# A change to a kernel

A Trainium2 kernel in raw Bass. Each change is traced through the code before it is run; then its result is given, and at the end why.

## The inputs

From the reference program:

~~~python
D_MODEL = 1024
BATCH = 1
SEQ = 2048
DEPTH = 2
CHUNK = 64
MEM_LEN = 256
HEAD_DIM = 64
EPS = 1e-6
A_HEADS = 8
A_KV_HEADS = 2
A_WINDOW = 128
A_WIN_CHUNKS = A_WINDOW // CHUNK
B_HEADS = 8
SB_BLOCK = 128
C_HEADS = 16
C_KV_LATENT = 256
IDX_HEADS = 8
IDX_DIM = 64
C_TOPK_MAX = 256
C_BLOCK = 128
M_HEADS = 4
A_W = A_HEADS * HEAD_DIM
A_KVW = A_KV_HEADS * HEAD_DIM
B_W = B_HEADS * HEAD_DIM
C_W = C_HEADS * HEAD_DIM
M_W = M_HEADS * HEAD_DIM
EVEN_SPLITS = (A_W, A_KVW, A_KVW, A_W, B_W, B_W, B_W, B_W, M_W, M_W)
EVEN_IN = sum(EVEN_SPLITS)
EVEN_OUT = A_W + B_W + M_W
ODD_SPLITS = (C_W, C_KV_LATENT, IDX_HEADS * IDX_DIM, IDX_DIM, IDX_HEADS, C_W, M_W, M_W)
ODD_IN = sum(ODD_SPLITS)
ODD_OUT = C_W + M_W
N_EVEN = (DEPTH + 1) // 2
N_ODD = DEPTH // 2
kernel_name = 'hybrid_swa_stickbreak_dsa_memory_trunk'
_drawn_inputs = setup_inputs
def setup_inputs(seed: int = 0) -> dict:
    key = jax.random.key(seed)
    ks = jax.random.split(key, 20)
    def nrm(k, shape, scale):
        return jax.random.normal(k, shape, jnp.float32) * scale
    return {
        'x': nrm(ks[0], (BATCH, SEQ, D_MODEL), 1.0),
        'mem': nrm(ks[1], (BATCH, MEM_LEN, D_MODEL), 1.0),
        'e_norm': 1.0 + nrm(ks[2], (N_EVEN, D_MODEL), 0.02),
        'e_w_in': nrm(ks[3], (N_EVEN, D_MODEL, EVEN_IN), D_MODEL ** -0.5),
        'e_sinks': nrm(ks[4], (N_EVEN, A_HEADS), 0.5),
        'e_mem_norm': 1.0 + nrm(ks[5], (N_EVEN, D_MODEL), 0.02),
        'e_w_mem_kv': nrm(ks[6], (N_EVEN, D_MODEL, 2 * M_W), D_MODEL ** -0.5),
        'e_w_out': nrm(ks[7], (N_EVEN, EVEN_OUT, D_MODEL), EVEN_OUT ** -0.5),
        'o_norm': 1.0 + nrm(ks[8], (N_ODD, D_MODEL), 0.02),
        'o_w_in': nrm(ks[9], (N_ODD, D_MODEL, ODD_IN), D_MODEL ** -0.5),
        'o_kv_norm': 1.0 + nrm(ks[10], (N_ODD, C_KV_LATENT), 0.02),
        'o_w_uk': nrm(ks[11], (N_ODD, C_KV_LATENT, C_HEADS, HEAD_DIM), C_KV_LATENT ** -0.5),
        'o_w_uv': nrm(ks[12], (N_ODD, C_KV_LATENT, C_HEADS, HEAD_DIM), C_KV_LATENT ** -0.5),
        'o_mem_norm': 1.0 + nrm(ks[13], (N_ODD, D_MODEL), 0.02),
        'o_w_mem_kv': nrm(ks[14], (N_ODD, D_MODEL, 2 * M_W), D_MODEL ** -0.5),
        'o_w_out': nrm(ks[15], (N_ODD, ODD_OUT, D_MODEL), ODD_OUT ** -0.5),
        'final_norm': 1.0 + nrm(ks[16], (D_MODEL,), 0.02),
    }
def setup_inputs(seed=0):
    import zlib
    import numpy as np
    out = dict(_drawn_inputs(seed))
    spreads = {}
    factors = {'e_sinks': 3.945,
     'e_mem_norm': 5.96,
     'o_kv_norm': 8.0,
     'o_mem_norm': 8.0,
     'final_norm': 2.862}
    for name, (base, spread) in spreads.items():
        noise = np.random.default_rng([zlib.crc32(name.encode()), seed]).standard_normal(out[name].shape)
        drawn = base * np.exp(spread * noise) if base else spread * noise
        out[name] = __import__('jax').numpy.asarray(drawn.astype(out[name].dtype))
    for name, factor in factors.items():
        out[name] = (out[name] * factor).astype(out[name].dtype)
    return out
~~~

## The kernel

This version passes the check below. Parts that the changes do not touch are left out, as marked.

~~~python
from contextlib import ExitStack
import concourse.bass as bass
from concourse import mybir
F32 = mybir.dt.float32
BF16 = mybir.dt.bfloat16
F32R = mybir.dt.float32r
I32 = mybir.dt.int32
U32 = mybir.dt.uint32
U8 = mybir.dt.uint8
ALU = mybir.AluOpType
ACT = mybir.ActivationFunctionType
AX_X = mybir.AxisListType.X
P = 128
S = 2048
D = 1024
NT = S // P
HD = 64
EPS = 1e-6
MEM = 256
TOPK = 256
LAT = 256
A_HEADS, B_HEADS, C_HEADS, I_HEADS, M_HEADS = 8, 8, 16, 8, 4
SCALE = HD ** -0.5
IDX_SCALE = (HD ** -0.5) * (I_HEADS ** -0.5)
MASKED = -1.0e30
NEVER = -3.0e38
YW = 1280
BANK = 512
SIGN = 0x80000000
PIECE = 1024
PB = PIECE // P
GB = BANK // P
FM0 = {"qa": 0, "ka": 4, "qb": 5, "kb": 9, "qm": 13}
# ... lines 34 to 39 stand in the diff
    return [(a, min(w, n - a)) for a in range(0, n, w)]
class Scope:
    made = 0
    def __init__(self, nc):
        self.nc = nc
        self.ctx = ExitStack()
        Scope.made += 1
        self.tag = f"s{Scope.made}_"
        self.taken = []
    def __enter__(self):
        return self
    def __exit__(self, *e):
        if self.taken and e[0] is None:
            with self.nc.Block() as block:
                @block.sync
                def _(sp):
                    for s in self.taken:
                        sp.sem_clear(s)
        self.ctx.close()
    def close(self):
        self.__exit__(None, None, None)
    def sb(self, name, shape, dt=F32, side=None):
        return self.ctx.enter_context(self.nc.sbuf_tensor(self.tag + name, shape, dt, side=side))
    def ps(self, name, shape, dt=F32):
        return self.ctx.enter_context(self.nc.psum_tensor(self.tag + name, shape, dt))
    def sem(self, name):
        self.taken.append(self.ctx.enter_context(self.nc.semaphore(self.tag + name)))
        return self.taken[-1]
    def sems(self, name, n):
        return [self.sem(f"{name}{k}") for k in range(n)]
class Constants:
    pass
def distances(nc, out, W):
    with Scope(nc) as sc:
        ramp = sc.sb("ramp", [P, W], I32)
        ramp_made = sc.sem("ramp_made")
        floats_made = sc.sem("floats_made")
        with nc.Block() as block:
            @block.gpsimd
            def _(pool):
                nc.gpsimd.iota(ramp[:], pattern=[[-1, W]], base=W - P, channel_multiplier=1).then_inc(ramp_made, 1)
            @block.vector
            def _(dve):
                dve.wait_ge(ramp_made, 1)
                nc.vector.tensor_copy(out[:], ramp[:]).then_inc(floats_made, 1)
                dve.wait_ge(floats_made, 1)
                nc.vector.scalar_tensor_tensor(out=out[:], in0=out[:], scalar=-1.0, in1=out[:],
                                               op0=ALU.mult, op1=ALU.min)
def make_constants(nc, sc, e_sinks):
    c = Constants()
    c.ident = sc.sb("ident", [P, P])
    c.identb = sc.sb("identb", [P, P], BF16)
    c.causal = sc.sb("causal", [P, P], BF16)
    c.window = sc.sb("window", [P, 2 * P])
    c.zero_bias = sc.sb("zero_bias", [P, MEM])
    c.slope_a = sc.sb("slope_a", [P, A_HEADS])
    c.slope_c = sc.sb("slope_c", [P, C_HEADS])
    c.scale_m = sc.sb("scale_m", [P, M_HEADS])
    c.fm_scale0 = sc.sb("fm_scale0", [P, 16])
    c.fm_scale1 = sc.sb("fm_scale1", [P, 16])
    c.fm_one = sc.sb("fm_one", [P, 8])
    c.sink = sc.sb("sink", [P, A_HEADS])
    distances(nc, c.window, 2 * P)
    with Scope(nc) as st:
        cleared = st.sem("cleared")
        sinks_in = st.sem("sinks_in")
        with nc.Block() as block:
            @block.gpsimd
            def _(pool):
                for t in (c.ident, c.identb, c.causal):
# ... lines 110 to 140 left out
def norm_rows(nc, c, src, gain, T, W, dstT=None, out=None):
    nt, kt = T // P, W // P
    pairs = nt // 2
    TPB = 4
    with Scope(nc) as sc:
# ... lines 146 to 152 left out
        x_in = sc.sems("x_in", pairs)
# ... lines 154 to 164 left out
        with nc.Block() as block:
# ... lines 166 to 194 left out
                    nc.scalar.activation(rms[:, 2 * q:2 * q + 2], rms[:, 2 * q:2 * q + 2], ACT.Sqrt
                                         ).then_inc(root_made, 1)
                    if dstT is not None and q:
                        hi_part(2 * q - 2)
                        hi_part(2 * q - 1)
                if dstT is not None:
                    hi_part(nt - 2)
                    hi_part(nt - 1)
            @block.vector
            def _(dve):
                def mean(q):
                    dve.wait_ge(squared, 2 * q + 2)
                    nc.vector.tensor_scalar(rms[:, 2 * q:2 * q + 2], ss[:, 2 * q:2 * q + 2], 1.0 / W, EPS,
                                            ALU.mult, ALU.add).then_inc(mean_made, 1)
                def normalize(t):
                    nc.vector.scalar_tensor_tensor(out=x[:, t, :], in0=x[:, t, :], scalar=rstd[:, t:t + 1],
                                                   in1=g[:], op0=ALU.mult, op1=ALU.mult).then_inc(normed, 1)
                def low_part(t):
                    dve.wait_ge(hi_made, t + 1)
                    at = slice(t * P, (t + 1) * P)
                    nc.vector.tensor_tensor(dstT[1][:, :, at], tp[t % TPB][:, 0:W].rearrange("p (k t) -> p k t", k=kt),
                                            dstT[0][:, :, at].bitcast(F32), ALU.subtract).then_inc(evacuated, 1)
                mean(0)
                for q in range(pairs):
                    dve.wait_ge(root_made, q + 1)
                    nc.vector.reciprocal(rstd[:, 2 * q:2 * q + 2], rms[:, 2 * q:2 * q + 2]).then_inc(rstd_made, 1)
                    dve.wait_ge(rstd_made, q + 1)
                    if q == 0:
                        dve.wait_ge(g_in, 16)
                    normalize(2 * q)
                    if q + 1 < pairs:
                        mean(q + 1)
                    normalize(2 * q + 1)
                    if dstT is not None and q:
                        low_part(2 * q - 2)
                        low_part(2 * q - 1)
                if dstT is not None:
                    low_part(nt - 2)
                    low_part(nt - 1)
            if dstT is not None:
                @block.tensor
                def _(pe):
                    for t in range(nt):
                        pe.wait_ge(normed, t + 1)
                        if t >= TPB:
                            pe.wait_ge(evacuated, t - TPB + 1)
                        for j in range(kt):
                            last = nc.tensor.transpose(tp[t % TPB][:, j * P:(j + 1) * P],
                                                       x[:, t, j * P:(j + 1) * P], c.ident[:])
                        last.then_inc(turned, 1)
def in_pairs(eng, n, body):
    if n // 2 > 1:
        with eng.Fori(0, n // 2) as i:
            for k in range(2):
                body(i, k)
    elif n // 2 == 1:
        for k in range(2):
            body(0, k)
    if n % 2:
        body(n // 2, 0)
def split_matmuls(nc, out, sta, mov, last):
    n = len(sta)
    for j, ((sh, sl), (mh, ml)) in enumerate(zip(sta, mov)):
        nc.tensor.matmul(out, sh, mh, start=(j == 0), stop=False)
        nc.tensor.matmul(out, sh, ml, start=False, stop=False)
        ins = nc.tensor.matmul(out, sl, mh, start=False, stop=(j == n - 1))
    ins.then_inc(last, 1)
def project(nc, srcT, KT, T, w_fm, nfm, fm_scale, fm_out, tm_jobs, WW=2 * P, beside=None, fetch=(), fetched_from=0,
            between=None):
    gw = min(BANK, T)
# ... lines 265 to 270 stand in the diff
    def tokens(j, t0, n):
        return tuple(part[t0 // seg][:, j, t0 % seg:t0 % seg + n] for part in srcT)
    with Scope(nc) as sc:
        raw = sc.sb("w", [P, KT, WW])
        w = [raw[:, :, k * P:(k + 1) * P] for k in range(2)]
        wh = [sc.sb(f"wh{k}", [P, KT, WW], F32R) for k in range(2)]
        wl = [sc.sb(f"wl{k}", [P, KT, WW], F32R) for k in range(2)]
        parts = [sc.sb(f"parts{k}", [P, 2, gw], F32R) for k in range(4)]
        scale = sc.sb("scale", [P, 2])
        ready = sc.sb("ready", [P, 1])
        gate = sc.sb("gate", [P, 1])
        rows = [t[:].bitcast(F32) for t in parts]
        acc = [sc.ps(f"acc{k}", [P, BANK]) for k in range(4)]
        w_in = sc.sems("w_in", 2)
        wide_in = sc.sem("wide_in")
        set_up = sc.sem("set_up")
        w_hi = sc.sem("w_hi")
        w_split = sc.sem("w_split")
        summed = sc.sem("summed")
        used = sc.sem("used")
# ... lines 291 to 297 stand in the diff
        jobs = nfm + len(tm_jobs)
        with nc.Block() as block:
# ... lines 300 to 307 stand in the diff
                                 .rearrange("a p k m -> p (a k) m")).then_inc(w_in[k], 16)
                in_pairs(sp, nfm, step)
                for n, job in enumerate(tm_jobs):
                    x0 = 0
                    sp.wait_ge(w_split, nfm + n + 2)
                    for wd, _, width, _ in job:
                        sp.dma_start(raw[:, :, x0:x0 + width], wd.rearrange("(k p) n -> p k n", p=P)
                                     ).then_inc(wide_in, 16)
                        x0 += width
            def low_parts(i, k):
                for g in range(ng):
                    nc.gpsimd.wait_ge(raw_made, (i * 2 + k) * ng + g + 5)
                    b = (k * ng + g) % 4
                    nc.gpsimd.tensor_tensor(parts[b][:, 1, :], parts[b][:, 1, :].bitcast(F32),
                                            parts[b][:, 0, :].bitcast(F32), ALU.subtract).then_inc(lo_made, 1)
            def weights(eng, ops, low_parts):
                eng.sem_inc(used, 2)
                ops.memset(ready[:], 0.0).then_inc(set_up, 1)
                eng.wait_ge(set_up, 1)
                def split(m, k, src, arrived, count, width):
                    eng.wait_ge(used, m + 1)
                    eng.wait_ge(arrived, count)
                    ops.tensor_tensor(gate[:], ready[:], ready[:], ALU.add)
                    ops.tensor_copy(wh[k][:, :, 0:width], src).then_inc(w_hi, 1)
                    eng.wait_ge(w_hi, m + 1)
                    ops.tensor_tensor(wl[k][:, :, 0:width], src,
                                      wh[k][:, :, 0:width].bitcast(F32), ALU.subtract).then_inc(w_split, 1)
                def split_job(m):
                    if m < jobs:
                        width = widths[m - nfm]
                        split(m, m % 2, raw[:, :, 0:width], wide_in, pieces_by[m - nfm], width)
                def step(i, k):
                    low_parts(i, k)
                    split(i * 2 + k + 2, k, w[k], w_in[k], i * 16 + 32, P)
                for m in range(2):
                    split(m, m, w[m], w_in[m], 16, P)
                in_pairs(eng, nfm - 2, step)
                for n in range(nfm - 2, nfm):
                    low_parts(n // 2, n % 2)
                    split_job(n + 2)
                for m in range(nfm + 2, jobs):
                    split_job(m)
            if beside:
                @block.gpsimd
                def _(pool):
                    weights(pool, nc.gpsimd, low_parts)
                block.vector(beside)
            else:
                @block.gpsimd
                def _(pool):
                    in_pairs(pool, nfm, low_parts)
                @block.vector
                def _(dve):
                    weights(dve, nc.vector, lambda i, k: None)
# ... lines 362 to 377 stand in the diff
                                      [tokens(j, g * gw, gw) for j in range(KT)], summed)
                    pe.wait_ge(summed, (i * 2 + k) * ng + ng)
                    pe.sem_inc(used, 1)
                in_pairs(pe, nfm, step)
                freed = {(r // ng % 2 * ng + r % ng) % 4: r + 5 for r in range(ng * nfm)}
                for n, width in enumerate(widths):
                    m = nfm + n
                    pe.wait_ge(w_split, m + 3)
                    for t in range(nt):
                        r = n * nt + t
                        pe.wait_ge(rowed, r + 1)
                        if r in freed:
                            pe.wait_ge(raw_made, freed[r])
                        split_matmuls(nc, acc[r % 4][:, 0:width], [tokens(j, t * P, P) for j in range(KT)],
                                      [(wh[m % 2][:, j, 0:width], wl[m % 2][:, j, 0:width]) for j in range(KT)],
                                      summed)
                    pe.wait_ge(summed, ng * nfm + (n + 1) * nt)
                    pe.sem_inc(used, 1)
            @block.scalar
            def _(act):
                for k in range(4):
                    act.sem_inc(stored[k], 16)
                def store(i, k, g):
                    b = (k * ng + g) % 4
                    r = (i * 2 + k) * ng + g
                    act.wait_ge(lo_made, r + 1)
                    act.dma_start(fm_out[:, bass.ds((i * 2 + k) * P, P), g * gw:(g + 1) * gw].rearrange(
                        "n p t -> p n t"), parts[b][:].bitcast(F32)).then_inc(stored[b], 16)
                def step(i, k):
                    nc.scalar.copy(scale[:, k:k + 1], fm_scale[:, bass.ds(i * 2 + k, 1)]).then_inc(scale_set, 1)
                    act.wait_ge(scale_set, i * 2 + k + 1)
                    for g in range(ng):
                        b = (k * ng + g) % 4
                        act.wait_ge(stored[b], (i * 32 + k * 16 + 16) if ng == 4 else (i * 16 + 16))
                        act.wait_ge(summed, (i * 2 + k) * ng + g + 1)
                        nc.scalar.mul(parts[b][:, 0, :], acc[b][:, 0:gw], scale[:, k:k + 1])
                        nc.scalar.mul(parts[b][:, 1, :].bitcast(F32), acc[b][:, 0:gw], scale[:, k:k + 1]
                                      ).then_inc(raw_made, 1)
                        if g:
                            store(i, k, g - 1)
                    store(i, k, ng - 1)
                def step_between(i, k):
                    nc.scalar.copy(scale[:, k:k + 1], fm_scale[:, i * 2 + k:i * 2 + k + 1]).then_inc(scale_set, 1)
                    act.wait_ge(scale_set, i * 2 + k + 1)
                    for g in range(ng):
                        b = (k * ng + g) % 4
                        r = (i * 2 + k) * ng + g
                        act.wait_ge(stored[b], 16 * (r // 4) + 16)
                        act.wait_ge(summed, r + 1)
                        nc.scalar.mul(parts[b][:, 0, :], acc[b][:, 0:gw], scale[:, k:k + 1])
                        nc.scalar.mul(parts[b][:, 1, :].bitcast(F32), acc[b][:, 0:gw], scale[:, k:k + 1]
                                      ).then_inc(raw_made, 1)
# ... lines 430 to 435 stand in the diff
                    in_pairs(act, nfm, step)
                fm_uses = [len([r for r in range(nfm * ng) if (r // ng % 2 * ng + r % ng) % 4 == k]) for k in range(4)]
                for k in range(4):
                    act.wait_ge(stored[k], 16 * (fm_uses[k] + 1))
                sent = [0] * 4
                for n, job in enumerate(tm_jobs):
                    for t in range(nt):
                        r = n * nt + t
                        q = r // TG
                        if r % TG == 0 and sent[q % 4]:
                            act.wait_ge(rows_out[q % 4], sent[q % 4])
                        act.wait_ge(summed, ng * nfm + r + 1)
                        x0 = 0
                        for _, _, width, silu in job:
                            last = nc.scalar.activation(rows[q % 4][:, r % TG, x0:x0 + width],
                                                        acc[r % 4][:, x0:x0 + width], ACT.Silu if silu else ACT.Copy)
                            x0 += width
                        last.then_inc(rowed, 1)
                        if r % TG == TG - 1:
                            act.wait_ge(rowed, r + 5)
                            x0 = 0
                            for _, od, width, _ in job:
                                act.dma_start(od[(t - TG + 1) * P:(t + 1) * P, :].rearrange("(t p) n -> p t n", p=P),
                                              rows[q % 4][:, :, x0:x0 + width]).then_inc(rows_out[q % 4], 16)
                                x0 += width
                                sent[q % 4] += 16
                        if between:
                            between(act, ng * nfm + r)
                for k in range(4):
                    if sent[k]:
                        act.wait_ge(rows_out[k], sent[k])
class Unit:
    def __init__(self, j, hh, b, kbs):
        self.j, self.hh, self.b, self.kbs = j, hh, b, kbs
class Group:
    def __init__(self, ui, u, a, m, first, last):
        self.ui, self.u, self.a, self.m, self.first, self.last = ui, u, a, m, first, last
def groups_of(units, latest_first=False):
    out = []
    for ui, u in enumerate(units):
        parts = chunks(len(u.kbs), GB)
        u.first, u.ng = len(out), len(parts)
        for n, (a, m) in enumerate(reversed(parts) if latest_first else parts):
            out.append(Group(ui, u, a, m, n == 0, n == len(parts) - 1))
    return out
def shares(n, of_vector):
    who = ["v" if of_vector(k) else "s" for k in range(n)]
    return who, [who[:k + 1].count(who[k]) for k in range(n)], {w: who.count(w) for w in "vs"}
def load_head(sp, qs, kh, kl, q_rows, k_rows, arrived, nk):
    for n in range(2):
        half = slice(n * HD, (n + 1) * HD)
        sp.dma_start(qs[half, :].bitcast(F32), q_rows[n]).then_inc(arrived, 16)
        sp.dma_start(kh[half, :].bitcast(F32), k_rows[0]).then_inc(arrived, 16)
        sp.dma_start(kl[half, :].bitcast(F32), k_rows[1]).then_inc(arrived, 16)
def score_group(nc, out, qs, kh, kl, b, k0, w, stop=True):
    qb = qs[:, b * P:(b + 1) * P]
    nc.tensor.matmul(out, qb, kh[:, k0:k0 + w], start=True, stop=False)
    return nc.tensor.matmul(out, qb, kl[:, k0:k0 + w], start=False, stop=stop)
def transpose_group(nc, c, t_ps, probs, g, turned):
    for x in range(g.m):
        last = nc.tensor.transpose(t_ps[:, x * P:(x + 1) * P], probs[:, x * P:(x + 1) * P], c.ident[:])
    last.then_inc(turned, 1)
def values_group(nc, o_ps, pT, v, g, vc, fed):
    for x in range(g.m):
        for r in range(0, P, HD):
            last = nc.tensor.matmul(o_ps[r:r + HD, 0:HD], pT[:, x * P + r:x * P + r + HD],
                                    v[:, g.u.kbs[g.a + x], vc:vc + HD],
                                    start=(g.first and x == 0), stop=(g.last and x == g.m - 1),
                                    skip_group_check=True)
    last.then_inc(fed, 1)
def sparse_attention(nc, c, fm, kc, vc, gc, y, scores):
# ... lines 507 to 515 left out
    slot = [sum(1 for e in ends[:ui] if e == ends[ui]) for ui in range(len(units))]
    made_by = [sum(1 for e in ends if e <= n) for n in range(NG // BATCH)]
    with Scope(nc) as sc:
# ... lines 519 to 536 left out
        head_in = sc.sems("head_in", 2)
        v_in = sc.sems("v_in", 2)
        g_in = sc.sems("g_in", 2)
        y_stored = sc.sems("y_stored", 2)
# ... lines 541 to 549 left out
        with nc.Block() as block:
            @block.sync
            def _(sp):
                def load_part(h, x0, x1, arrived):
                    q_row = (FM1["qc"] + h // 2) * P + h % 2 * HD
                    for n in range(2):
                        half = slice(n * HD, (n + 1) * HD)
                        sp.dma_start(qs[h % 2][half, x0:x1].bitcast(F32), fm[n, q_row:q_row + HD, x0:x1]
                                     ).then_inc(arrived, 16)
                        sp.dma_start(kh[h % 2][half, x0:x1].bitcast(F32), kc[0, h * HD:(h + 1) * HD, x0:x1]
                                     ).then_inc(arrived, 16)
                        sp.dma_start(kl[h % 2][half, x0:x1].bitcast(F32), kc[1, h * HD:(h + 1) * HD, x0:x1]
# ... lines 562 to 639 left out
            def _(act):
                def exponential(k):
# ... lines 642 to 648 left out
                    part = k - u.first
                    nc.scalar.activation(e, e, ACT.Exp, bias=nmx[:, us:us + 1], scale=slope[2 * u.j + u.hh],
                                         accum_out=rsum[:, us, part:part + 1]).then_inc(exp_made, 1)
# ... lines 652 to 662 left out
            def _(dve):
# ... lines 664 to 668 left out
                def bias(k):
# ... lines 670 to 673 left out
                    part = k - u.first
# ... lines 675 to 678 left out
                    nc.vector.tensor_tensor_reduce(
                        out=probs[k % R][:, 0:g.m * P], in0=s_ps[k % 4][:, 0:g.m * P],
                        in1=scores(u.b)[:, g.a * P:(g.a + g.m) * P], scale=1.0, scalar=NEVER, op0=ALU.add,
                        op1=ALU.max, accum_out=mx[:, us, part:part + 1]).then_inc(biased, 1)
# ... lines 683 to 691 left out
                def output(ui):
# ... lines 693 to 704 left out
                    cc = slice(HD * u.hh, HD * u.hh + HD)
# ... lines 706 to 724 left out
def stick_breaking(nc, c, fm, vals, gates, y_dram):
# ... lines 726 to 733 left out
    slot = [sum(1 for e in ends[:ui] if e == ends[ui]) for ui in range(len(units))]
    made_by = [sum(1 for e in ends if e <= n) for n in range(NG // BATCH)]
# ... lines 736 to 747 left out
    with Scope(nc) as sc:
# ... lines 749 to 761 left out
        head_in = sc.sems("head_in", 2)
        v_in = sc.sems("v_in", 2)
        g_in = sc.sems("g_in", 2)
        y_stored = sc.sems("y_stored", 2)
# ... lines 766 to 774 left out
        with nc.Block() as block:
            @block.sync
            def _(sp):
                def load_part(h, x0, x1, arrived):
                    q_row, k_row = ((FM0[name] + h // 2) * P + h % 2 * HD for name in ("qb", "kb"))
                    for n in range(2):
                        half = slice(n * HD, (n + 1) * HD)
                        sp.dma_start(qs[h % 2][half, x0:x1].bitcast(F32), fm[n, q_row:q_row + HD, x0:x1]
                                     ).then_inc(arrived, 16)
                        sp.dma_start(kh[h % 2][half, x0:x1].bitcast(F32), fm[0, k_row:k_row + HD, x0:x1]
                                     ).then_inc(arrived, 16)
                        sp.dma_start(kl[h % 2][half, x0:x1].bitcast(F32), fm[1, k_row:k_row + HD, x0:x1]
# ... lines 787 to 898 left out
            def _(dve):
# ... lines 900 to 917 left out
                def output(ui):
# ... lines 919 to 923 left out
                    cc = slice(HD * u.hh, HD * u.hh + HD)
# ... lines 925 to 950 left out
def short_attention(nc, c, sets):
    HS = 4
    W = 2 * P
# ... lines 954 to 958 left out
    with Scope(nc) as sc:
        NB = min(NS, 2)
# ... lines 961 to 981 left out
        first_in = sc.sems("first_in", NS)
        rest_in = sc.sems("rest_in", NS)
        v_in = sc.sems("v_in", NS)
        g_in = sc.sems("g_in", NS)
# ... lines 986 to 996 left out
        y_stored = sc.sems("y_stored", NS)
# ... lines 998 to 1000 left out
        with nc.Block() as block:
            @block.sync
            def _(sp):
                counts = [[0, 0] for _ in sets]
                def load(si):
# ... lines 1006 to 1008 left out
                    for x, (hi, lo) in enumerate(d.k):
                        nk = hi.shape[-1]
                        for half in range(2):
                            rows = slice(half * HD, half * HD + HD)
# ... lines 1013 to 1016 left out
                    for a in range(2):
                        cols = slice(a * HT, a * HT + HT)
                        for x in range(HS):
                            for half in range(2):
                                sp.dma_start(q[t][half * HD:half * HD + HD, x, cols].bitcast(F32),
                                             d.q[x][half][:, cols]).then_inc((rest_in if a else first_in)[si], 16)
                                counts[si][a] += 16
                        if a == 0:
# ... lines 1025 to 1027 left out
                            sp.dma_start(v[t][:, 0:d.v.shape[1] * d.v.shape[2]].rearrange(
                                "p (b n) -> p b n", b=d.v.shape[1]), d.v).then_inc(v_in[si], 16)
                            sp.dma_start(gt[t][:], d.gate).then_inc(g_in[si], 16)
                def store(si, a):
                    rows = slice(a * NT // 2, (a + 1) * NT // 2)
# ... lines 1033 to 1155 left out
            def _(dve):
# ... lines 1157 to 1161 left out
                def maxima(n):
# ... lines 1163 to 1172 left out
                    hs = slice(d.head, d.head + HS)
# ... lines 1174 to 1207 left out
def index_scores(nc, c, fm, scores):
# ... lines 1209 to 1214 left out
    with Scope(nc) as sc:
# ... lines 1216 to 1222 left out
        loaded = sc.sems("loaded", 2)
# ... lines 1224 to 1295 left out
class Search:
    B0 = TOPK // P
    NB = NT - B0
    ND = 10
    NA = NB - ND
    PER = 7
    def __init__(self, nc, sc, scores):
# ... lines 1303 to 1307 left out
        self.high, self.low = (sc.sb(name, [P, self.NA], U32) for name in ("high", "low"))
        self.cnt = sc.sb("cnt", [P, self.ND])
        self.balance = sc.sb("balance", [P, self.NA])
        self.most = sc.sb("most", [P, self.NA])
# ... lines 1312 to 1321 left out
    def start(self, dve):
# ... lines 1323 to 1325 left out
        for n in range(self.NA):
# ... lines 1327 to 1334 left out
    def bits(self, dve, first, last):
        v, ND, NB, NA = self.nc.vector, self.ND, self.NB, self.NA
        for i in range(first, last):
            self.link(dve, v.tensor_tensor(self.cand[:], self.best[:], self.bit[:], ALU.bitwise_or))
            self.as_float(dve, self.cand)
            for n in range(ND):
                b = n + self.B0
                if n >= 2:
                    dve.wait_ge(self.counted, i * ND + n - 1)
                v.tensor_scalar(self.junk[n % 2][:, 0:(b + 1) * P], self.scores(b),
                                self.thr[:, n:n + 1].bitcast(F32), None, ALU.is_ge, ALU.add,
                                accum_out=self.cnt[:, n:n + 1]).then_inc(self.counted, 1)
            v.tensor_scalar(self.bit[:], self.bit[:], 1, None, ALU.logical_shift_right)
            dve.wait_ge(self.counted, i * ND + ND)
            v.tensor_scalar(self.enough[:, 0:ND], self.cnt[:], TOPK - 0.5, None, ALU.is_ge).then_inc(self.ch, 1)
            dve.wait_ge(self.balanced, i * NA + NA)
            v.tensor_tensor(self.enough[:, ND:NB], self.balance[:], self.most[:], ALU.is_le).then_inc(self.ch, 1)
            self.links += 2
            dve.wait_ge(self.ch, self.links)
            self.link(dve, v.copy_predicated(self.best[:], self.enough[:], self.cand[:]))
    def balances(self, act, upto):
        NA, ND = self.NA, self.ND
        for k in range(self.given, upto):
            i, n = k // NA, k % NA
            b = ND + n + self.B0
            if n == 0:
                act.wait_ge(self.ch, i * self.PER + 5)
            if k >= 2:
                act.wait_ge(self.balanced, k - 1)
            self.nc.scalar.activation(self.signs[k % 2][:, 0:(b + 1) * P], self.scores(b), ACT.Sign, scale=-1.0,
                                      bias=self.thr[:, ND + n:ND + n + 1].bitcast(F32),
                                      accum_out=self.balance[:, n:n + 1]).then_inc(self.balanced, 1)
        self.given = max(self.given, upto)
    def settle(self, dve):
# ... lines 1369 to 1380 left out
        for n in range(self.NA):
# ... lines 1382 to 1387 left out
        dve.wait_ge(self.recounted, self.NA)
        self.link(dve, v.tensor_scalar(self.enough[:, ND:NB], self.cnt[:, 0:self.NA], TOPK - 0.5, None, ALU.is_ge))
        self.link(dve, v.copy_predicated(best, self.enough[:, ND:NB], cand))
        self.as_float(dve, self.best)
class Selection:
    def __init__(self, nc, sc, search, scores, neg_dist):
        self.nc, self.search, self.scores, self.neg_dist = nc, search, scores, neg_dist
        self.even = [sc.sb(f"even{k}", [P, S]) for k in range(2)]
        self.rank = [sc.sb(f"rank{k}", [P, S]) for k in range(2)]
        self.room = sc.sb("room", [P, search.NB])
        self.count = sc.sb("count", [P, search.NB])
        self.pre = sc.sem("pre")
        self.step = sc.sem("step")
    def stages(self, n):
        v, search = self.nc.vector, self.search
        L = (n + search.B0 + 1) * P
        t = search.thr[:, n:n + 1].bitcast(F32)
        sc_b, ev, rk = self.scores(n + search.B0), self.even[n % 2][:, 0:L], self.rank[n % 2][:, 0:L]
        room, above = self.room[:, n:n + 1], self.count[:, n:n + 1]
        def count():
            v.tensor_scalar(search.junk[n % 2][:, 0:L], sc_b, t, None, ALU.is_gt, ALU.add, accum_out=above)
# ... lines 1409 to 1420 left out
    def run(self, dve):
        v, search = self.nc.vector, self.search
        for b in range(search.B0):
# ... lines 1424 to 1428 left out
        for n in range(0, search.NB, 2):
# ... lines 1430 to 1435 left out
def out_project(nc, c, y_dram, w_out, resid, gain, h_dst=None, early=None, late_dram=None, out=None):
    KY, KD = YW // P, D // P
    XN = 1 if early else 2
    with Scope(nc) as sc:
# ... lines 1440 to 1454 left out
        w_in = sc.sems("w_in", KY)
# ... lines 1456 to 1458 left out
        y_in = sc.sems("y_in", 2)
        x_in = sc.sems("x_in", 3)
# ... lines 1461 to 1473 left out
        h_stored = sc.sems("h_stored", 3)
        late_stored = sc.sem("late_stored")
        out_stored = sc.sems("out_stored", 2)
# ... lines 1477 to 1481 left out
        with nc.Block() as block:
            @block.sync
            def _(sp):
# ... lines 1485 to 1488 left out
                def store_late(n):
                    if early and n >= NT // 2:
                        sp.wait_ge(x_taken, n + 1)
                        at = slice((n - NT // 2) * P, (n - NT // 2 + 1) * P)
# ... lines 1493 to 1537 left out
            def _(pe):
# ... lines 1539 to 1557 left out
                def product(n, half):
                    x0 = half * BANK
                    if half == 0:
# ... lines 1561 to 1564 left out
                    for j in range(KY):
                        if n == 0 and half == 0:
# ... lines 1567 to 1672 left out
def token_view(d, col, w):
    return d.rearrange("(t p) n -> p t n", p=P)[:, :, bass.ds(col, w)]
def memory_heads(fm, km, vm, gm, y, ycol):
    def rows(d, first, h):
        return [d[n, first * P + h * HD:first * P + (h + 1) * HD, :] for n in range(2)]
    return HeadSet([rows(fm, FM0["qm"], h) for h in range(M_HEADS)], [rows(km, 0, h) for h in range(M_HEADS)],
                   token_view(vm, 0, 2 * P), token_view(gm, 0, 2 * P), token_view(y, ycol, 2 * P),
                   [SCALE] * M_HEADS, False, 0)
def window_heads(fm, va, ga, y, i):
    def rows(first, h):
        return [fm[n, first * P + h * HD:first * P + (h + 1) * HD, :] for n in range(2)]
    return HeadSet([rows(FM0["qa"], 4 * i + x) for x in range(4)], [rows(FM0["ka"], i)],
                   token_view(va, i * HD, HD), token_view(ga, i * 2 * P, 2 * P), token_view(y, i * 2 * P, 2 * P),
                   slopes(A_HEADS)[4 * i:4 * i + 4], True, 4 * i)
def trunk(nc, a, out):
    def dram(name, shape):
        return nc.dram_tensor(name, shape, F32, kind="Internal").ap()
    def parts(name, shape):
        return dram(name, (2,) + shape)
    x, mem = a["x"][0], a["mem"][0]
    fm0, fm1 = parts("fm0", (NFM * P, S)), parts("fm1", (NFM * P, S))
    va, ga = dram("va", (S, P)), dram("ga", (S, A_HEADS * HD))
    vb, gb = dram("vb", (S, B_HEADS * HD)), dram("gb", (S, B_HEADS * HD))
    gm0, gm1 = dram("gm0", (S, M_HEADS * HD)), dram("gm1", (S, M_HEADS * HD))
    km0, km1 = parts("km0", (MEM, MEM)), parts("km1", (MEM, MEM))
    vm0, vm1 = dram("vm0", (MEM, MEM)), dram("vm1", (MEM, MEM))
    late_dram = [dram(f"late{k}", (P, D // P, HT)) for k in range(2)]
    y0, y1 = dram("y0", (S, YW)), dram("y1", (S, YW))
    h1 = dram("h1", (S, D))
    ckv, gc = dram("ckv", (S, LAT)), dram("gc", (S, C_HEADS * HD))
    kc, vc = parts("kc", (C_HEADS * HD, S)), dram("vc", (S, C_HEADS * HD))
    def wide(WW, *parts):
        jobs, room = [], 0
        for w, c0, od, width, silu in parts:
            a = 0
            while a < width:
                if not room:
                    jobs.append([])
                    room = WW
                n = min(room, width - a)
                jobs[-1].append((w[:, c0 + a:c0 + a + n], od[:, a:a + n], n, silu))
                a, room = a + n, room - n
        return jobs
    with Scope(nc) as top:
        c = make_constants(nc, top, a["e_sinks"])
        memory_kv(nc, c, mem, a["e_mem_norm"], a["e_mem_k"], a["e_w_mem_kv"][0][:, MEM:2 * MEM], km0, vm0)
        memory_kv(nc, c, mem, a["o_mem_norm"], a["o_mem_k"], a["o_w_mem_kv"][0][:, MEM:2 * MEM], km1, vm1)
        with Scope(nc) as sc:
            hT = [sc.sb(f"hT{n}", [P, D // P, S], F32R) for n in range(2)]
            norm_rows(nc, c, x, a["e_norm"], S, D, dstT=hT)
            w = a["e_w_in"][0]
            project(nc, [[t] for t in hT], D // P, S, a["e_fm"], NFM, c.fm_scale0, fm0,
                    wide(3 * P, (w, 640, va, 128, False), (w, 768, ga, 512, True), (w, 2304, vb, 512, False),
                         (w, 2816, gb, 512, True), (w, 3584, gm0, 256, True)), WW=3 * P)
        short_attention(nc, c, [window_heads(fm0, va, ga, y0, 0), window_heads(fm0, va, ga, y0, 1),
                                memory_heads(fm0, km0, vm0, gm0, y0, (A_HEADS + B_HEADS) * HD)])
        stick_breaking(nc, c, fm0, vb, gb, y0)
        w, scale, QC = a["o_w_in"][0], c.fm_scale1, FM1["qc"]
        early = Scope(nc)
        hT = [early.sb(f"hT{k}", [P, D // P, HT], F32R, side="right") for k in range(2)]
        out_project(nc, c, y0, a["e_w_out"][0], x, a["o_norm"], h_dst=h1, early=hT, late_dram=late_dram)
        with Scope(nc) as sc:
            late = [sc.sb(f"late{k}", [P, D // P, HT], F32R) for k in range(2)]
            project(nc, list(zip(hT, late)), D // P, S, a["o_fm"][0:QC], QC, scale[:, 0:QC], fm1[:, 0:QC * P, :],
                    [], fetch=[(t[:].bitcast(F32), d) for t, d in zip(late, late_dram)], fetched_from=HT)
        with Scope(nc) as sc:
            all_scores = sc.sb("scores", [P, P * (NT * (NT + 1) // 2)])
            def scores(b):
                o = P * (b * (b + 1) // 2)
                return all_scores[:, o:o + (b + 1) * P]
# ... lines 1743 to 1752 stand in the diff
                    project(nc, [[t] for t in hT], D // P, HT, a["o_fm"][QC:NFM], NFM - QC, scale[:, QC:NFM],
                            fm1[:, QC * P:NFM * P, at],
                            wide(2 * P, (w, 1024, ckv[at, :], LAT, False), (w, 1864, gc[at, :], 1024, True),
                                 (w, 3144, gm1[at, :], 256, True)), beside=beside, fetch=fetch,
# ... lines 1757 to 1765 stand in the diff
                     fetch=[(t[:].bitcast(F32), d) for t, d in zip(hT, late_dram)])
                early.close()
                with Scope(nc) as part:
                    neg_dist = part.sb("neg_dist", [P, S])
                    distances(nc, neg_dist, S)
                    selection = Selection(nc, part, search, scores, neg_dist)
                    cT = [part.sb(f"cT{k}", [P, LAT // P, S], F32R) for k in range(2)]
                    norm_rows(nc, c, ckv, a["o_kv_norm"], S, LAT, dstT=cT)
                    uv = a["o_w_uv"][0].rearrange("l h d -> l (h d)")
                    project(nc, [[t] for t in cT], LAT // P, S, a["o_uk"], 8, c.fm_one, kc, wide(2 * P, (uv, 0, vc, 1024, False)),
                            beside=selection.run)
                short_attention(nc, c, [memory_heads(fm1, km1, vm1, gm1, y1, C_HEADS * HD)])
            sparse_attention(nc, c, fm1, kc, vc, gc, y1, scores)
        out_project(nc, c, y1, a["o_w_out"][0], h1, a["final_norm"].rearrange("(a n) -> a n", a=1), out=out[0])
def tiles(w, starts):
    import numpy as np
    return np.ascontiguousarray(np.stack([w[:, s:s + P].reshape(-1, P, P).transpose(1, 0, 2) for s in starts]))
def kernel(**inputs):
    import numpy as _np
    import concourse.bacc as _bacc
    from concourse import mybir as _mybir
    from concourse.bass_utils import run_bass_kernel_spmd as _run
    nc = _bacc.Bacc("TRN2", target_bir_lowering=False, num_devices=1)
    arrays = {k: _np.ascontiguousarray(v) for k, v in inputs.items()}
    e, o = arrays["e_w_in"][0], arrays["o_w_in"][0]
    arrays["e_fm"] = tiles(e, [0, 128, 256, 384, 512] + list(range(1280, 2304, 128)) + [3328, 3456])
    arrays["o_fm"] = tiles(o, list(range(1280, 1793, 128)) + list(range(0, 1024, 128)) + [2888, 3016])
    arrays["e_mem_k"] = tiles(arrays["e_w_mem_kv"][0], [0, 128])
    arrays["o_mem_k"] = tiles(arrays["o_w_mem_kv"][0], [0, 128])
    arrays["o_uk"] = tiles(arrays.pop("o_w_uk")[0].reshape(LAT, C_HEADS * HD), list(range(0, 1024, 128)))
    aps = {k: nc.dram_tensor("in_" + k, v.shape, _mybir.dt.from_np(v.dtype), kind="ExternalInput").ap()
           for k, v in arrays.items()}
    out = nc.dram_tensor("out_0", (1, S, D), _mybir.dt.float32, kind="ExternalOutput").ap()
    trunk(nc, aps, out)
    r = _run(nc, [{"in_" + k: v for k, v in arrays.items()}], core_ids=[0])
    return r.results[0]["out_0"]
~~~

## The check

Each version is built for the chip and then run in the instruction-level simulator with its race detector on. The run must end, and the outputs must be finite and agree with the reference within bounds. A version can fail by a data race, a semaphore race, a deadlock, NaN or inf, wrong values, a read of memory that it has not written, or a refusal by the build. The simulator fills memory that was never written with NaN and refuses most reads of bytes that still belong to an earlier tile.

## Change 1, to the kernel above

~~~diff
--- before.py
+++ after.py
@@ -34,6 +34,7 @@
 FM1 = {"qi": 0, "ki": 4, "qc": 5, "qm": 13}
 NFM = 15
 HT = S // 2
+BITS1 = 17
 def slopes(n):
     return [2.0 ** (-8.0 * h / n) for h in range(1, n + 1)]
 def chunks(n, w):
@@ -265,6 +266,7 @@
     ng = T // gw
     nt = T // P
     TG = 2
+    fetch_parts = (T - fetched_from) // gw if fetch else 0
     widths = [sum(width for _, _, width, _ in job) for job in tm_jobs]
     pieces_by = [16 * sum(len(job) for job in tm_jobs[:n + 1]) for n in range(len(tm_jobs))]
     seg = T // len(srcT[0])
@@ -291,7 +293,7 @@
         scale_set = sc.sem("scale_set")
         raw_made = sc.sem("raw_made")
         lo_made = sc.sem("lo_made")
-        fetched = sc.sem("fetched")
+        fetched = sc.sems("fetched", fetch_parts)
         stored = sc.sems("stored", 4)
         rowed = sc.sem("rowed")
         rows_out = sc.sems("rows_out", 4)
@@ -300,8 +302,10 @@
             @block.sync
             def _(sp):
                 sp.sem_inc(w_split, 2)
-                for t, d in fetch:
-                    sp.dma_start(t, d).then_inc(fetched, 16)
+                for a in range(fetch_parts):
+                    for t, d in fetch:
+                        part = slice(a * t.shape[2] // fetch_parts, (a + 1) * t.shape[2] // fetch_parts)
+                        sp.dma_start(t[:, :, part], d[:, :, part]).then_inc(fetched[a], 16)
                 def step(i, k):
                     sp.wait_ge(w_split, i * 2 + k + 1)
                     sp.dma_start(w[k], w_fm[bass.ds(i * 2 + k, 1), :, :, :]
@@ -362,16 +366,14 @@
             @block.tensor
             def _(pe):
                 pe.sem_inc(raw_made, 4)
-                if fetch and not fetched_from:
-                    pe.wait_ge(fetched, 16 * len(fetch))
                 pe.sem_inc(rowed, 4)
                 def step(i, k):
                     pe.wait_ge(w_split, i * 2 + k + 3)
                     for g in range(ng):
                         r = (i * 2 + k) * ng + g
                         bank = (k * ng + g) % 4
-                        if fetch and fetched_from and g * gw == fetched_from:
-                            pe.wait_ge(fetched, 16 * len(fetch))
+                        if fetch and g * gw >= fetched_from:
+                            pe.wait_ge(fetched[(g * gw - fetched_from) // gw], 16 * len(fetch))
                         pe.wait_ge(raw_made, r + 1)
                         split_matmuls(nc, acc[bank][:, 0:gw],
                                       [(wh[k][:, j, 0:P], wl[k][:, j, 0:P]) for j in range(KT)],
@@ -430,6 +432,7 @@
                         between(act, r)
                         store(i, k, g)
                 if between:
+                    between(act, -1)
                     for n in range(nfm):
                         step_between(n // 2, n % 2)
                 else:
@@ -1743,10 +1746,13 @@
             index_scores(nc, c, fm1, scores)
             with Scope(nc) as sel:
                 search = Search(nc, sel, scores)
-                slots = 2 * (NFM - QC) + 6 * (HT // P)
+                wide_slots, slots, ramps = 2 * (NFM - QC), 6 * (HT // P), (3, 5)
+                spans = [ramp + 2 * wide_slots + slots for ramp in ramps]
+                span = sum(spans) - 17
                 def balances_due(half):
                     def between(act, r):
-                        search.balances(act, search.NA * 32 * (half * slots + r + 1) // (2 * slots))
+                        gone = sum(spans[:half]) + ramps[half] + r + 1 + min(r + 1, wide_slots)
+                        search.balances(act, min(search.NA * (32 if half else BITS1), -(-search.NA * 32 * gone // span)))
                     return between
                 def rest(half, beside, fetch=()):
                     at = slice(half * HT, (half + 1) * HT)
@@ -1757,9 +1763,9 @@
                             between=balances_due(half))
                 def search_first(dve):
                     search.start(dve)
-                    search.bits(dve, 0, 16)
+                    search.bits(dve, 0, BITS1)
                 def search_rest(dve):
-                    search.bits(dve, 16, 32)
+                    search.bits(dve, BITS1, 32)
                     search.settle(dve)
                 rest(0, search_first)
                 rest(1, search_rest,
~~~

### Trace

Step 1. The diff, hunk by hunk.
- `BITS1 = 17` is a new constant.
- In `project`, `fetch_parts` is `(T - fetched_from) // gw`, or 0 without a fetch.
- `fetched` turns from one semaphore into a list of `fetch_parts`.
- On the sync queue each fetch is cut along axis 2, with one semaphore per cut.
- On PE, the up-front wait goes. The wait at `g * gw == fetched_from` becomes one wait for every `g * gw >= fetched_from`.
- On ACT, `between(act, -1)` is issued before the feature-major steps.
- In `trunk`, the pacing formula for `search.balances` is new, with a cap per half. The split of `search.bits` moves from 16 to `BITS1`.

Step 2. Fetch in the first odd `project`. T = 2048, `gw` = 512, `ng` = 4, `fetched_from` = 1024, so `fetch_parts` = 2. Each late tile is [128, 8, 1024], so a = 0 gives columns 0:512 and a = 1 gives 512:1024. `t[:]` is an AP, and `late_dram` has the same three axes (P, 8, HT), so both slices match. `srcT` is `zip(hT, late)`, so `seg` = 1024. For g = 2, `tokens(j, 1024, 512)` reads late columns 0:512; for g = 3, columns 512:1024. The waits index (1024-1024)//512 = 0 and (1536-1024)//512 = 1. The cut read is the cut waited for.

Step 3. Is the count full? Each semaphore takes two DMAs of 16, and PE waits for `16 * len(fetch)` = 32. The Trainium skill's DMA page warns that two DMAs sharing a semaphore can satisfy a partial count, but 32 is the whole sum for that semaphore, with no later increment on it. The wait stands inside a `Fori` body for nfm = 5 (two loop trips of two, plus one tail). Repeated waits on a value that never falls pass at once.

Step 4. Fetch in `rest(1)`. T = 1024, `fetched_from` = 0, `ng` = 2, `fetch_parts` = 2. g = 0 waits on `fetched[0]` and g = 1 on `fetched[1]`, before `split_matmuls` reads columns 0:512 and 512:1024 of hT. Does the token-major part read hT with no wait now that the up-front one is gone? All of it follows `in_pairs(pe, nfm, step)` on PE, where both semaphores were already waited for in the first step. The fetch overwrites hT read by `rest(0)`; those reads were complete, since PE's `pe.wait_ge(summed, ng * nfm + (n + 1) * nt)` closes the previous block. No hazard appears.

Step 5. Calls without fetch. `fetch_parts` = 0, so `sems` returns an empty list, the sync loop is empty, and `if fetch and ...` stops before indexing. The scope's clear list is one shorter. In fetching calls it is one longer, against the 256 semaphores on the core, of which some are reserved. Descriptor counts stay small: 128 partitions by 8 runs over 16 engines.

Step 6. Pacing constants. B0 = 2, NB = 14, ND = 10, NA = 4, so there are 128 balances in all. NFM - QC = 10, so `wide_slots` = 20. The wide jobs are 1 + 4 + 1 = 6, each with 8 token tiles, so `slots` = 48. `spans` = [3+40+48, 5+40+48] = [91, 93], and `span` = 184 - 17 = 167. The calls run r = -1, then 0..19 in `step_between`, then 20..67.

Step 7. Does half 0 give DVE exactly what 17 bits need? DVE waits for `self.balanced` up to 16*4+4 = 68 in the last bit. At r = -1, `gone` = 3 and ceil(384/167) = 3. At r = 19, `gone` = 3+20+20 = 43 and ceil(5504/167) = 33. At r = 67, `gone` = 3+68+20 = 91 and ceil(11648/167) = 70, capped at 4*17 = 68. So ACT issues k = 0..67. Without the cap, k = 68 would wait for bit 17's threshold, which DVE does not make in this block; the `min` prevents that. The supply meets the demand with two to spare.

Step 8. Half 1. At r = -1, `gone` = 91+5 = 96 and ceil(12288/167) = 74, so k = 68..73 run. k = 68 has i = 17 and waits ch >= 124; DVE's `bits(17, 32)` makes that with no help from ACT, as bit 16 ended in half 0. k = 72 waits ch >= 131, which needs bit 17's `enough`, hence balanced >= 72, supplied by k = 68..71 already issued ahead. At r = 67, `gone` = 184 and ceil(23552/167) = 142, capped at 128. DVE's last bit needs 128. Both sides agree.

Step 9. Can the earlier call at r = -1 close a cycle? In half 0, k = 0 waits ch >= 5. That comes from `search.start` and the first `cand` and `as_float` links on DVE. The body of `start` is partly left out; the visible ACT side offers it no increment other than `balanced`, and `bits` counts in `balanced` only after the thresholds exist. While ACT stands there, PE can fill four banks and then waits on `w_split`; Pool waits on `raw_made`. None of these is awaited by DVE's printed search code. ACT resumes once DVE advances, so no circle forms.

Step 10. Are search buffers safe at the new split and pace? `signs[k % 2]` is reused under `act.wait_ge(self.balanced, k - 1)`, which for k = 68 is 67. `balance` of bit i+1 is written only after ch reaches (i+1)*7+5, beyond bit i's `enough` and copy. `thr` is rewritten for the next bit only after DVE waited for all four balances. `links`, `given`, and the semaphores belong to `search` in the outer `sel` scope, so they are not cleared between the halves. `counted` is indexed by absolute i: bit 17 starts at 170, where bit 16 left it. `bits(0,17)` and `bits(17,32)` cover all 32 bits once, before `settle`.

Step 11. The other user of `beside` passes no `between`, so `if between:` skips the new call. `min(r + 1, wide_slots)` is 0 at r = -1, and `range(self.given, upto)` never goes backwards, because `given` keeps the maximum. No SBUF or PSUM tile grows, and no arithmetic of the results changes.

Step 12. Weighing. Every fetched cut has its own full wait before its first read, and both halves' balance totals equal DVE's needs. The riskiest new access is PE's read of hT columns 512:1024 in `rest(1)`, closed by `pe.wait_ge(fetched[(g * gw - fetched_from) // gw], 16 * len(fetch))`. The riskiest count is 68, closed by the `min` with `BITS1`. What remains is the unseen part of `start`. The forecast is a pass.

Verdict before the run: it passes the check (chance of passing: 94 in 100).

### Result

The version passed the check. It also gave the right result on a Trainium2 chip.

## Why change 1 passed

A near version deadlocked:

~~~text
DeadlockException: Deadlock detected!
simulate(): machine quiescent with 40 timeline(s) still parked — deadlock:
  core 0 I-24577: parked on SemWait { wait: SyncWait { sync_type: semaphore, id: 168, ant_name: Some("s22_rowed"), wait_mode: sem_ge_imm, wait_value: Some(46), wait_reg: None }, receive_overhead_ns: 29 }
  core 0 I-245
~~~

From that version to this one:

~~~diff
--- before.py
+++ after.py
@@ -35,4 +35,5 @@
 NFM = 15
 HT = S // 2
+BITS1 = 17
 def slopes(n):
     return [2.0 ** (-8.0 * h / n) for h in range(1, n + 1)]
@@ -1752,5 +1753,5 @@
                     def between(act, r):
                         gone = sum(spans[:half]) + ramps[half] + r + 1 + min(r + 1, wide_slots)
-                        search.balances(act, min(search.NA * 32, -(-search.NA * 32 * gone // span)))
+                        search.balances(act, min(search.NA * (32 if half else BITS1), -(-search.NA * 32 * gone // span)))
                     return between
                 def rest(half, beside, fetch=()):
@@ -1763,7 +1764,7 @@
                 def search_first(dve):
                     search.start(dve)
-                    search.bits(dve, 0, 16)
+                    search.bits(dve, 0, BITS1)
                 def search_rest(dve):
-                    search.bits(dve, 16, 32)
+                    search.bits(dve, BITS1, 32)
                     search.settle(dve)
                 rest(0, search_first)
~~~

The fragile place is the first half, where ACT issues balances that need thresholds DVE must make in the same block. The rule comes from the code: the first balance of each bit (k a multiple of 4) waits `act.wait_ge(self.ch, i * self.PER + 5)` with i = k // 4, and `rest(0, search_first)` runs only the bits that `search_first` names.

In the near version `search.bits(dve, 0, 16)` gives thresholds for k = 0..63, yet the cap is 128. At r = 60, gone = 3 + 61 + 20 = 84 and ceil(10752/167) = 65, so ACT reaches k = 64 and waits for ch >= 117. Only bit 16 makes that, and it sits in the next block. ACT stops after token row 40, with `rowed` at 4 + 41 = 45. PE at row 45 waits for 46. The message shows exactly that: `s22_rowed`, wait_value 46. That this parked instruction is PE's is likely, since the message names no engine.

Here the cap `search.NA * (32 if half else BITS1)` is 68, while the uncapped value at r = 67 is 70. `search.bits(dve, 0, BITS1)` supplies bit 16, so k = 64..67 complete, and DVE's last wait is also 68. The kernel before the change was protected by its old formula, which gave 128 * 68 / 136 = 64 at the end of half 0, exactly 16 bits.

The trace in hindsight. The forecast was right. Step 7 decided it: it found the uncapped 70, the cap of 68 and the missing bit 17 threshold behind it. One statement there is false: "The supply meets the demand with two to spare". After the cap ACT issues 68 and DVE waits for 68, so none is spare; the two extra are what the `min` removes. The other recounted numbers hold, among them 74, 124, 131, 142 and 170. Step 9 rested on the left-out body of `start`, and step 10 on left-out lines for where the search semaphores are made; the passing run settles both doubts for this version.

To carry over. When work for one engine is paced by a formula across two blocks, compute the furthest item issued before the block ends and check that the other engine makes its input inside that block, and that the number issued is at least the number awaited.
